# A change to a kernel

A Trainium2 kernel in raw Bass. Each change is traced through the code before it is run; then its result is given, and at the end why.

## The inputs

From the reference program:

~~~python
D_MODEL = 1024
BATCH = 1
SEQ = 512
DEPTH = 1
N_META = 16
ATTN_HEADS = 4
ATTN_HEAD_DIM = 64
ATTN_VALUE_DIM = 2 * ATTN_HEAD_DIM
ATTN_WIDTH = ATTN_HEADS * ATTN_VALUE_DIM
CONV_WIDTH = D_MODEL - ATTN_WIDTH
CONV_K = 3
MIX_WIDTH = ATTN_WIDTH + CONV_WIDTH
IN_PROJ_WIDTH = 3 * ATTN_WIDTH + 3 * CONV_WIDTH
N_EXPERTS = 16
EC_CAPACITY_FACTOR = 2
D_FF_EXPERT = 2 * D_MODEL
ROPE_THETA = 10000.0
Q_BLOCK = 128
NORM_EPS = 1e-6
DEPTH_2 = 2
CHUNK = 64
N_MEM = 256
N_A_LAYERS = DEPTH_2 // 2
N_B_LAYERS = DEPTH_2 - N_A_LAYERS
EPS = 1e-6
M_HEADS = 4
M_HEAD_DIM = D_MODEL // M_HEADS
M_WIDTH = M_HEADS * M_HEAD_DIM
CONV_W = 4
B_HEADS = 8
QK_NOPE = 128
QK_ROPE = 64
QK_HEAD = QK_NOPE + QK_ROPE
V_HEAD = 128
B_WIDTH = B_HEADS * V_HEAD
Q_LORA = 384
KV_LORA = 256
MEM_HEADS = 4
MEM_HEAD_DIM = 128
MEM_WIDTH = MEM_HEADS * MEM_HEAD_DIM
A_IN = 2 * M_WIDTH + 3 * M_WIDTH + 2 * M_HEADS + 2 * MEM_WIDTH
B_IN = Q_LORA + B_WIDTH + 2 * MEM_WIDTH
A_MIX = M_WIDTH + MEM_WIDTH
def setup_inputs(seed=0):
    out = dict(first_inputs(seed))
    for name, value in second_inputs(seed + 1).items():
        if name != "x":
            out[name + "_2"] = value
    return out
def setup_inputs(seed=0):
    import zlib
    import numpy as np
    out = dict(_drawn_inputs(seed))
    spreads = {}
    factors = {'lambda_q1': 8.0,
     'attn_subln_g': 4.578,
     'ffn_norm_g': 4.658,
     'a_norm_2': 6.581,
     'a_conv_b_2': 64.0,
     'a_ig_bias_2': 200.0,
     'a_h_norm_2': 8.0,
     'b_norm_2': 8.0,
     'b_q_lat_norm_2': 8.0,
     'b_q_gain_2': 8.0,
     'kv_norm_2': 8.0,
     'kv_lat_norm_2': 8.0,
     'k_gain_2': 8.0,
     'mem_norm_2': 8.0,
     'mem_q_gain_2': 8.0,
     'mem_k_gain_2': 8.0}
    for name, (base, spread) in spreads.items():
        noise = np.random.default_rng([zlib.crc32(name.encode()), seed]).standard_normal(out[name].shape)
        drawn = base * np.exp(spread * noise) if base else spread * noise
        out[name] = __import__('jax').numpy.asarray(drawn.astype(out[name].dtype))
    for name, factor in factors.items():
        out[name] = (out[name] * factor).astype(out[name].dtype)
    return out
~~~

## The kernel

This version passes the check below. Parts that the changes do not touch are left out, as marked.

~~~python
from contextlib import ExitStack
import numpy as np
import concourse.bass as bass
from concourse import mybir
F32 = mybir.dt.float32
F32R = mybir.dt.float32r
U32 = mybir.dt.uint32
ALU = mybir.AluOpType
ACT = mybir.ActivationFunctionType
AX = mybir.AxisListType
P = 128
D = 1024
KD = D // P
META = 16
SEQ = 512
# ... lines 16 to 27 left out
MEM = 256
MH, MDH = 4, 256
MW = MH * MDH
MEMH, MEMD = 4, 128
BH = 8
# ... lines 33 to 35 left out
NEG = -1.0e30
# ... lines 37 to 46 left out
def fixed_tables():
# ... lines 48 to 57 left out
    after = (i[:, None] > i[None, :])
    causal = np.where(i[None, :] > i[:, None], NEG, 0.0)
    chunk = np.where(i[None, :] // 64 > i[:, None] // 64, NEG, 0.0)
# ... lines 61 to 71 left out
        self.sem, self.count = sem, 0
# ... lines 73 to 81 left out
        self.stage, self.stage_sems, self.cooling, self.cleared = 0, [], [], []
        self.ps = ctx.enter_context(nc.psum_tensor("ps", [P, 8, 512], F32))
# ... lines 84 to 87 left out
        self.low_ring = self.ring_at + 6 * SLOT * 4
# ... lines 89 to 96 left out
        self.after = self.masks[:, 3 * P:4 * P]
        self.causal = self.masks[:, 4 * P:5 * P]
        self.chunk = self.masks[:, 5 * P:6 * P]
# ... lines 100 to 106 left out
        self.arena = self.keep_end
        self.dve_steps = Steps(self.lasting("dve_step"))
# ... lines 109 to 114 left out
        self.taken = 0
# ... lines 116 to 120 left out
    def sem(self, name):
        s = self.nc.alloc_semaphore(name)
        self.stage_sems.append(s)
        return s
# ... lines 125 to 134 left out
        self.cooling, self.cleared, self.stage_sems = self.cleared + self.stage_sems, [], []
        self.stage += 1
    def at(self, name, shape, offset, dt=F32):
# ... lines 138 to 143 left out
    def area(self, name, shape, offset, dt=F32):
        assert self.arena + offset + 4 * int(np.prod(shape[1:])) <= 229344, name
        return self.at(name, shape, self.arena + offset, dt)
# ... lines 147 to 210 left out
class SplitGemm:
    def __init__(self, m, name, jobs, slots, banks=8, bank_order=None, bank_waits=None):
        self.m, self.name, self.jobs, self.banks = m, name, jobs, banks
        self.bank_waits = bank_waits or {}
        bank_order = bank_order or range(banks)
        self.first, self.ns = m.taken, len(slots)
# ... lines 217 to 222 left out
        self.steps, self.place, self.units, self.first_unit = [], [], [], []
# ... lines 224 to 289 left out
        for wait in self.bank_waits.get(unit.bank, ()):
# ... lines 291 to 297 left out
    def multiply(self, pe, unit, w, a, first, last):
        job, u = self.jobs[unit.job], unit.u
        cols = self.block(unit.job)[2]
        for i, (x, y) in enumerate(((0, 0), (0, 1), (1, 0))):
            if job["kind"] == "features":
                lhs, rhs = w[:, x, u * P:min((u + 1) * P, cols)], a[:, y, 0:self.tokens(job)]
            else:
                t0, rows = job["tiles"][u]
                lhs, rhs = a[:, x, t0:t0 + rows], w[:, y, 0:cols]
            ins = pe.matmul(self.psum(unit), lhs, rhs, start=(first and i == 0), stop=(last and i == 2))
        return ins
    def products(self, pe, after=None, start=0, stop=None):
        for s in range(start, len(self.steps) if stop is None else stop):
            j, k = self.steps[s][0], self.place[s]
            job, n_units, k_tiles = self.jobs[j], self.main_units(j), self.block(j)[1]
            if k == 0 and "split_ready" in job:
                pe.wait_ge(*job["split_ready"])
            w, a = self.w_split[s % self.ns], self.split_of(s)
            self.wait_low(pe, s)
            for u in range(n_units):
                unit = self.units[self.first_unit[j] + u]
                if k == 0:
                    self.wait_bank(pe, unit)
                ins = self.multiply(pe, unit, w, a, k == 0, k == k_tiles - 1)
                if k == k_tiles - 1 and u < n_units - 1:
                    ins.then_inc(self.ready, 1)
            ins.then_inc(self.used, 1)
            for work in (after or {}).get(s, []):
                work()
# ... lines 327 to 343 left out
        for wait in self.jobs[j].get("ready", {}).get(k, ()):
# ... lines 345 to 361 left out
    def take(self, engine, unit):
        engine.wait_ge(*unit.done)
        ins = self.jobs[unit.job]["take"](None, unit.u, self.psum(unit))
        if ins is None:
            engine.sem_inc(self.out[unit.engine], 1)
        else:
            ins.then_inc(self.out[unit.engine], 1)
    def split(self, which, engine, after=None, start=0):
# ... lines 370 to 405 left out
class PairGemm(SplitGemm):
# ... lines 407 to 419 left out
    def multiply(self, pe, unit, w, a, first, last):
        psum, u = self.psum(unit), unit.u
        for i, (x, y) in enumerate(((0, 0), (0, 1), (1, 0))):
            for b in range(psum.shape[1]):
                if self.jobs[unit.job]["kind"] == "features":
                    lhs, rhs = w[:, x, u * P:(u + 1) * P], a[:, y, b * HALF1:(b + 1) * HALF1]
                else:
                    t0, rows = TILES1[2 * u + b]
                    lhs, rhs = a[:, x, t0:t0 + rows], w[:, y, :]
                ins = pe.matmul(psum[:, b, :], lhs, rhs, start=(first and i == 0), stop=(last and i == 2))
        return ins
class FeatureGemm:
    def __init__(self, m, name, kept, takes, pair, slots):
        self.m, self.kept, self.takes = m, kept, takes
        self.ns, self.n_steps = len(slots), 2 * len(takes)
# ... lines 435 to 438 left out
        self.units = []
# ... lines 440 to 472 left out
    def take(self, dve, u):
        dve.wait_ge(self.used, 2 * u + 2)
        self.takes[u](self.psum).then_inc(self.took, 1)
# ... lines 476 to 485 left out
def first_layer_stage(m, tok, hn, qk, v, raw, turns, rot_work, kept, slots, late_slots, mixed, names, at, start_at, scales_at,
                      out_slots, load_early, beside):
    others = len(m.stage_sems)
    nc, ps, dram = m.nc, m.ps, m.dram
# ... lines 490 to 557 left out
    units = [(h, t) for h in range(AH) for t in range(tail)] + [(None, tail)]
# ... lines 559 to 562 left out
    st = m.area("da_st", [P, 4, 8], at)
# ... lines 564 to 572 left out
    nu = len(units)
# ... lines 574 to 576 left out
    bank_waits = {i: [(s["exped"], 2 * nu)] for i in range(4)}
# ... lines 578 to 580 left out
    out = out_gemm(m, "out1", mixed, tok, TILES1, out_slots, ready, [4, 5, 6, 0, 1, 2, 3, 7], banks=7,
                   bank_waits=bank_waits)
# ... lines 583 to 585 left out
    with nc.Block() as block:
# ... lines 587 to 608 left out
        def _(pe):
# ... lines 610 to 637 left out
            def scores(u):
                h, t = units[u]
                if u:
                    pe.wait_ge(s["exped"], 2 * u)
                else:
                    pe.wait_ge(qk_turned, 1)
                    pe.wait_ge(g.out["dve"], 3)
                for a in range(2):
                    keys = slice(a * HALF1, (a + 1) * HALF1)
                    if h is not None:
                        for i in range(2):
                            d = slice(64 * i, 64 * i + 64)
                            ins = pe.matmul(ps[:, 2 * i + a, 0:HALF1], qk[d, h, t * P:(t + 1) * P], qk[d, AH + h, keys],
                                            start=True, stop=True)
                            if a == 1:
                                ins.then_inc(s["scored"], 1)
                        continue
                    t0 = TILES1[t][0]
                    for h_ in range(AH):
                        for i in range(2):
                            d = slice(64 * i, 64 * i + 64)
                            ins = pe.matmul(ps[group(h_), 2 * i + a, 0:HALF1], qk_rows[d, h_ * L1 + t0:h_ * L1 + t0 + 32],
                                            qk[d, AH + h_, keys], start=True, stop=True)
                            if a == 1 and h_ == AH - 1:
                                ins.then_inc(s["scored"], 1)
            def turn(u, tiles):
                if 0 in tiles:
                    pe.wait_ge(s["weights"], u + 1)
                    if u == 0:
                        pe.wait_ge(g.out["dve"], 4)
                elif u:
                    pe.wait_ge(s["o_ready"], u)
                for k in tiles:
                    k0, w = TILES1[k]
                    ins = pe.transpose(ps[0:w, 4 + k // 4, (k % 4) * P:(k % 4 + 1) * P], e[:, u % 3, 0, k0:k0 + w], m.ident)
                ins.then_inc(s["turned"], 1)
            def values(u):
                h, t = units[u]
                pe.wait_ge(s["pt_ready"], u + 1)
                for k in range(nt):
                    if h is not None:
                        ins = pe.matmul(ps[:, 5, 0:AV], pt[:, u % 2, k, :], v[:, k, h * AV:(h + 1) * AV],
                                        start=(k == 0), stop=(k == nt - 1))
                        continue
                    for h_ in range(AH):
                        ins = pe.matmul(ps[group(h_), 5, 0:AV], pt[:, u % 2, k, group(h_)],
                                        v[:, k, h_ * AV:(h_ + 1) * AV], start=(k == 0), stop=(k == nt - 1))
                ins.then_inc(s["summed"], 1)
# ... lines 686 to 718 left out
        def _(act):
# ... lines 720 to 727 left out
            def take_turned(u):
                act.wait_ge(s["turned"], 2 * u + 1)
                nc.scalar.activation(pt[:, u % 2, 0:4, :], ps[:, 4, :].rearrange("p (k c) -> p k c", k=4), ACT.Copy)
            def take_last_turned(u):
                w = TILES1[-1][1]
                act.wait_ge(s["turned"], 2 * u + 2)
# ... lines 734 to 736 left out
            def take_values(u):
                h, t = units[u]
                act.wait_ge(s["summed"], u + 1)
                nc.scalar.activation(o[:, t, h or 0, :], ps[:, 5, 0:AV], ACT.Copy,
                                     scale=st[:, u % 4, 4:5]).then_inc(s["o_ready"], 1)
            def squares():
                act.wait_ge(n1["cleared"], 1)
# ... lines 744 to 752 left out
            def exp_lambda():
                act.wait_ge(sums, 2)
                nc.scalar.activation(ls[:, 2:4], ls[:, 0:2], ACT.Exp).then_inc(lambda_exps, 1)
# ... lines 756 to 775 left out
            act.wait_ge(s["squared"], nu)
# ... lines 777 to 779 left out
        def _(dve):
            step = m.dve_steps.on(dve)
            def turn(n):
                dve.wait_ge(swapped[n % 2], 4 * 16 * (n // 2 + 1))
                nc.vector.tensor_tensor(rot_work[:, n % 2, :], rot_work[:, n % 2, :], turns[:, 1, :],
                                        ALU.mult).then_inc(rot_taken, 1)
                step(nc.vector.tensor_tensor(qk[:, n, :], qk[:, n, :], turns[:, 0, :], ALU.mult))
                dve.wait_ge(rot_taken, n + 1)
                nc.vector.tensor_tensor(qk[:, n, :], qk[:, n, :], rot_work[:, n % 2, :], ALU.add).then_inc(rot_added, 1)
                dve.wait_ge(rot_added, n + 1)
                if n == 7:
                    dve.sem_inc(qk_turned, 1)
            def combine(u):
                b = u % 3
                of = lambda c, w=1: st[:, u % 4, c:c + w]
                dve.wait_ge(s["exped"], 2 * u + 2)
# ... lines 796 to 809 left out
            def maxima(u):
                for i in range(2):
                    dve.wait_ge(s["scored"], 2 * u + i + 1)
                    nc.vector.tensor_reduce(st[:, u % 4, i:i + 1], ps[:, pair(i), 0:HALF1],
                                            AX.XY, ALU.max, negate=True).then_inc(s["maxed"], 1)
            def take_tokens():
# ... lines 816 to 819 left out
                for t in order:
                    t0, n = TILES1[t]
                    for half in range(2):
                        dve.wait_ge(n1["turned"], u + 1)
# ... lines 824 to 862 left out
            nc.vector.memset(ss[:], 1.0).then_inc(s["cleared"], 1)
            nc.vector.memset(stage[:], 0.0).then_inc(n1["cleared"], 1)
            dve.wait_ge(s["cleared"], 1)
            dve.wait_ge(n1["cleared"], 1)
# ... lines 867 to 908 left out
        def _(pool):
# ... lines 910 to 932 left out
            for u in range(nu):
                pool.wait_ge(s["scored"], 2 * u + 2)
# ... lines 935 to 955 left out
def out_gemm(m, name, mixed, x, tiles, slots, ready=None, order=None, **banks):
    def take(c):
        def f(step, u, psum):
            to = x[0:tiles[u][1], u, c * 512:(c + 1) * 512]
            return m.nc.vector.tensor_tensor(to, psum, to, ALU.add)
        return f
# ... lines 962 to 967 left out
class KeptGemm(SplitGemm):
# ... lines 969 to 990 left out
    def high_of(self, act, s):
# ... lines 992 to 996 left out
        if s >= self.ns:
            act.wait_ge(self.used, s - self.ns + 1)
        self.m.nc.scalar.activation(self.w_split[s % self.ns][:, 0, :], self.weights(s), ACT.Copy).then_inc(self.high, 1)
# ... lines 1000 to 1011 left out
class MemoryKeys:
    def __init__(self, m, name, layer, rows, keys, banks, at):
# ... lines 1014 to 1018 left out
        self.turned, self.ready = m.sem(f"{name}_turned"), m.sem(f"{name}_ready")
# ... lines 1020 to 1042 left out
    def turn(self, pe):
        pe.wait_ge(self.scaled, 2 * MEMH)
        for pair in range(2):
            for h in range(2):
                for t in range(2):
                    c = (2 * h + t) * P
                    ins = pe.transpose(self.m.ps[:, self.banks[pair], c:c + P], self.head(t, 2 * pair + h), self.m.ident)
            ins.then_inc(self.turned, 1)
    def take(self, act):
        act.wait_ge(self.turned, 2)
        for pair in range(2):
            self.m.nc.scalar.activation(self.keys[:, 2 * pair:2 * pair + 2, :].rearrange("p h t -> p (h t)"),
                                        self.m.ps[:, self.banks[pair], :], ACT.Copy,
                                        scale=self.m.col("mem_k", self.layer)).then_inc(self.ready, 1)
def memory_rows(m, mem_x, mem_split, at):
    nc, ps = m.nc, m.ps
# ... lines 1059 to 1062 left out
    scaled, turned = m.sem("mem_scaled"), m.sem("mem_turned")
# ... lines 1064 to 1068 left out
    def on_tensor(pe):
        def turn(pair):
            pe.wait_ge(scaled, 2)
            if pair:
                pe.wait_ge(low, 2 * pair)
            for k in range(2):
                for t in range(2):
                    f = 2 * pair + k
                    ins = pe.transpose(ps[:, 7, k * MEM + t * P:k * MEM + (t + 1) * P], mem_x[:, t, f * P:(f + 1) * P],
                                       m.ident)
            ins.then_inc(turned, 1)
        return {FIRST + 2 * pair: [lambda pair=pair: turn(pair)] for pair in range(4)}
    def on_scalar(act):
# ... lines 1082 to 1092 left out
        def highs(pair):
            act.wait_ge(turned, pair + 1)
# ... lines 1095 to 1123 left out
def router_stage(m, h, w, w_loaded, mem_split, mk_rows, mv, ht, normed, small, slots, first_rows, xg):
    nc, ps = m.nc, m.ps
# ... lines 1126 to 1129 left out
    st = m.area("router_st", [P, 3, 8], small + 320)
    afft = m.area("router_afft", [P, SETS, L1], small + 416)
    at = small + 416 + 4 * SETS * L1
# ... lines 1133 to 1147 left out
    def take(dst):
        def f(step, u, psum):
            if dst is mk_rows:
                nc.scalar.wait_ge(resid_stored, 16 * nt)
                nc.scalar.wait_ge(s["normed"], nt)
            return nc.scalar.activation(dst[:, u, :], psum, ACT.Copy)
        return f
# ... lines 1155 to 1159 left out
    with nc.Block() as block:
# ... lines 1161 to 1180 left out
        def _(pe):
            def turn(t):
                n = TILES1[t][1]
                for half in range(2):
                    u = 2 * t + half
                    if u >= 3:
                        pe.wait_ge(s["evicted"], u - 2)
                    for k in range(4):
                        f = 4 * half + k
                        ins = pe.transpose(ps[:, 4 + u % 3, k * P:k * P + n], h[0:n, t, f * P:(f + 1) * P],
                                           m.ident[0:n, 0:n])
                    ins.then_inc(s["turned"], 1)
# ... lines 1193 to 1201 left out
            def turn_scores():
# ... lines 1203 to 1206 left out
                ins.then_inc(s["turned_scores"], 1)
# ... lines 1208 to 1217 left out
        def _(act):
            for i in range(NS):
                g.high_of(act, i)
            act.wait_ge(s["cleared"], 1)
# ... lines 1222 to 1229 left out
            nc.scalar.activation(aff[:], aff[:], ACT.Exp).then_inc(s["exped"], 1)
# ... lines 1231 to 1244 left out
        def _(dve):
            step = m.dve_steps.on(dve)
            nc.vector.memset(ss[:], 1.0).then_inc(s["cleared"], 1)
            step(nc.vector.memset(aff[:], 0.0))
            for u in range(2 * nt):
                t, half = divmod(u, 2)
                t0, n = TILES1[t]
                dve.wait_ge(s["turned"], u + 1)
# ... lines 1253 to 1273 left out
            nc.vector.tensor_tensor(aff[:], aff[:], spread(st[:, 0, 0:nt], NE), ALU.subtract).then_inc(s["shifted"], 1)
            dve.wait_ge(s["exped"], 1)
            step(nc.vector.tensor_reduce(st[:, 1, 0:nt], aff[:], AX.X, ALU.add))
            step(nc.vector.reciprocal(st[:, 2, 0:nt], st[:, 1, 0:nt]))
            nc.vector.tensor_tensor(aff[:], aff[:], spread(st[:, 2, 0:nt], NE), ALU.mult).then_inc(s["weighed"], 1)
            dve.wait_ge(s["turned_scores"], 1)
# ... lines 1280 to 1305 left out
class FinalWork:
    def __init__(self, m, x, gained, r, hn, mem_split, mk_rows, mv, weights, grow, numbers, y_split, hot, row, junks, at,
# ... lines 1308 to 1316 left out
        def take(dst):
            return lambda step, u, psum: m.nc.scalar.activation(dst[:, u, :], psum, ACT.Copy)
        jobs = [dict(kind="tokens", act=None, split=lambda k: mem_split[:, k], tiles=TILES2[:2], engine="act",
                     take=take(dst), early=True) for dst in (mk_rows, mv)]
# ... lines 1321 to 1323 left out
    def load(self, sp):
        m = self.m
        sp.dma_start(self.numbers[:], m.dram["numbers"].to_broadcast([CAP, SEQ])).then_inc(self.s["numbered"], 16)
# ... lines 1327 to 1330 left out
    def on_tensor(self, pe):
        m, s, ps = self.m, self.s, self.m.ps
# ... lines 1333 to 1343 left out
        def turn(u):
            t, half = divmod(u, 2)
            pe.wait_ge(s["normed"], t + 1)
            if u >= 2:
                pe.wait_ge(s["evicted"], u - 1)
            if u == 0:
                pe.wait_ge(s["summed"], 4)
            for k in range(4):
                f = 4 * half + k
                ins = pe.transpose(ps[:, 4 + u % 2, k * P:(k + 1) * P], self.x[:, t, f * P:(f + 1) * P], m.ident)
            ins.then_inc(s["turned"], 1)
# ... lines 1355 to 1360 left out
    def on_scalar(self, act):
# ... lines 1362 to 1379 left out
        act.wait_ge(s["cleared"], 1)
# ... lines 1381 to 1403 left out
    def on_vector(self, dve):
        m, s, g, ss, r, nc = self.m, self.s, self.g, self.ss, self.r, self.m.nc
        step = m.dve_steps.on(dve)
        nc.vector.memset(ss[:], 1.0).then_inc(s["cleared"], 1)
# ... lines 1408 to 1413 left out
        dve.wait_ge(s["cleared"], 1)
# ... lines 1415 to 1442 left out
        for u in range(8):
            half = u % 2
            dve.wait_ge(s["turned"], u + 1)
# ... lines 1446 to 1451 left out
def experts_stage(m, at, memory, final, rows_in, xg, mk):
    nc, ps = m.nc, m.ps
# ... lines 1454 to 1472 left out
    turned = m.sem("ex_hidden_turned")
# ... lines 1474 to 1497 left out
    with nc.Block() as block:
# ... lines 1499 to 1522 left out
        def _(pe):
            first_unit = 0
            def products(n, e, banks, parts, k0, start, stop):
                pe.wait_ge(low_done, e * PIECES + (n + 1))
                w = [x[:, n % NSPLIT, :].rearrange("p (k c) -> p k c", k=2) for x in (m.high, m.low_part)]
                for k in range(2):
                    for a, b in ((0, 0), (0, 1), (1, 0)):
                        for c in range(2):
                            ins = pe.matmul(ps[0:CAP, banks + c, :], parts[a][:, k0 + k, :],
                                            w[b][:, k, c * 512:(c + 1) * 512],
                                            start=start and k == 0 and a == b == 0,
                                            stop=stop and k == 1 and a == 1)
                ins.then_inc(used, 1)
# ... lines 1536 to 1545 left out
            def turn(unit):
                for k in range(KD):
                    ins = pe.transpose(ps[:, 6 + k // 4, (k % 4) * CAP:(k % 4 + 1) * CAP],
                                       hid[:, k * P:(k + 1) * P], m.ident[0:CAP, 0:CAP])
                ins.then_inc(turned, 1)
# ... lines 1551 to 1583 left out
        def _(act):
# ... lines 1585 to 1598 left out
            def take_turned(unit, part=h_part[0]):
                act.wait_ge(turned, unit + 1)
# ... lines 1601 to 1726 left out
        def _(pool):
# ... lines 1728 to 1744 left out
                wait_counted(pool, x_turned, e + 2, pool_passed)
                gather(e + 3)
                scatter(e)
                scattered(e)
            scatter(NE - 2)
            scattered(NE - 2)
# ... lines 1751 to 1757 stand in the diff
    scored = m.sem(f"{name}_scored")
    maxed = m.sem(f"{name}_maxed")
    exped = m.sem(f"{name}_exped")
    ready = m.sem(f"{name}_ready")
    turned = m.sem(f"{name}_turned")
    pt_ready = m.sem(f"{name}_pt_ready")
# ... lines 1764 to 1777 stand in the diff
            out.send(sp, 0)
            store(sp, out)
# ... lines 1780 to 1791 stand in the diff
                    pe.wait_ge(pt_ready, u - 1)
                for s in range(units[u]["width"] // P):
                    ins = pe.transpose(ps[:, 3 + u % 2, s * P:(s + 1) * P], probs[:, u % NB, s * P:(s + 1) * P],
                                       m.ident)
                ins.then_inc(turned, 1)
            def values(u):
                pe.wait_ge(pt_ready, u + 1)
                if u >= 2:
                    pe.wait_ge(taken, u - 1)
                vs = units[u]["values"]
                for s, v in enumerate(vs):
# ... lines 1803 to 1825 stand in the diff
            def norm(u):
                w = units[u]["width"]
                dve.wait_ge(exped, u + 1)
                step(nc.vector.reciprocal(st[:, u % NB, 2:3], st[:, u % NB, 1:2]))
                p = probs[:, u % NB, 0:w]
                nc.vector.tensor_scalar(p, p, st[:, u % NB, 2:3], None, ALU.mult).then_inc(ready, 1)
            def take(u):
# ... lines 1833 to 1843 stand in the diff
                    out.lows(dve, split_at[u])
# ... lines 1845 to 1853 stand in the diff
                        act.wait_ge(summed, n - 1)
                    nc.scalar.activation(pt[:, n % 2, 0:w], ps[:, 3 + n % 2, 0:w],
                                         ACT.Copy).then_inc(pt_ready, 1)
                if u < nu:
                    w = units[u]["width"]
# ... lines 1859 to 1871 stand in the diff
class PackGemm(SplitGemm):
    def place_splits(self, slots):
        self.w_split = [self.m.at(f"{self.name}_w{i}", [P, 2, 256], at, F32R) for i, at in enumerate(slots)]
    @staticmethod
    def tokens(job):
        return SEQ
# ... lines 1878 to 1890 left out
    def multiply(self, pe, unit, w, a, first, last):
        psum, u = self.psum(unit), unit.u
        if self.jobs[unit.job]["kind"] == "features":
            for i, (x, y) in enumerate(((0, 0), (0, 1), (1, 0))):
# ... lines 1895 to 1905 left out
def mixing_stage(m, hn, qk, v, y, mq, mk, mv, x, gained, r, at, out_slots, beside):
    nc, ps = m.nc, m.ps
# ... lines 1908 to 1918 left out
    probs = low("ma_probs", [P, 3, MEM], 5120)
# ... lines 1920 to 1979 left out
        return dict(kind=kind, act=hn, engine="act", take=take, early=True, spread=1)
# ... lines 1981 to 1986 left out
    MQ, MZ, QK, V, Z = 2, 3, 5, 13, 17
# ... lines 1988 to 1993 left out
    bank_waits = {unit.bank: [(g.out["act"], unit.count)] for unit in g.units[-3:]}
    bank_waits.update({3: [(s["y_taken"], 8)], 4: [(s["y_taken"], 8)], 5: [(s["p_ready"], 16)]})
# ... lines 1996 to 1998 left out
    out = out_gemm(m, "out2", y, x, TILES2, out_slots, ready, banks=6, bank_order=[5, 4, 3] + last_banks,
                   bank_waits=bank_waits)
# ... lines 2001 to 2005 left out
    def taken(j):
# ... lines 2007 to 2010 left out
    units = [(h, t) for h in range(MH) for t in range(4)]
# ... lines 2012 to 2018 left out
    with nc.Block() as block:
# ... lines 2020 to 2029 left out
        def _(pe):
# ... lines 2031 to 2037 left out
            def turn_gates():
                pe.wait_ge(*taken(0))
# ... lines 2040 to 2052 left out
            def decays(h):
# ... lines 2054 to 2056 left out
                else:
                    pe.wait_ge(s["exped"], 4 * h)
# ... lines 2059 to 2065 left out
            def scores(u):
                h, t = units[u]
                if u == 0:
                    pe.wait_ge(s["ma_pt_ready"], 16)
                else:
                    pe.wait_ge(s["p_ready"], u)
                if t == 0:
                    pe.wait_ge(s["silu_done"], NQK)
                for k in range(2):
                    ins = pe.matmul(ps[:, 5, 0:(t + 1) * P], qk[:, 2 * h + k, t * P:(t + 1) * P],
                                    qk[:, 8 + 2 * h + k, 0:(t + 1) * P], start=(k == 0), stop=(k == 1))
                ins.then_inc(s["scored"], 1)
            def turn(u):
                pe.wait_ge(s["p_ready"], u + 1)
                if u == 0:
                    pe.wait_ge(s["ma_exped"], 16)
                else:
                    pe.wait_ge(s["pt_ready"], u)
                for i in range(units[u][1] + 1):
                    ins = pe.transpose(ps[:, 6, i * P:(i + 1) * P], p[:, u % 2, i * P:(i + 1) * P], m.ident)
                ins.then_inc(s["turned"], 1)
            def values(u):
                h, t = units[u]
                pe.wait_ge(s["pt_ready"], u + 1)
                if u == 0:
                    pe.wait_ge(s["ma_taken"], 16)
                    pe.wait_ge(*taken(Z - 1))
                else:
                    pe.wait_ge(s["h_ready"], u)
                for i in range(t + 1):
                    ins = pe.matmul(ps[:, 7, 0:MDH], pt[:, u % 2, i * P:(i + 1) * P],
                                    v[:, i, h * MDH:(h + 1) * MDH], start=(i == 0), stop=(i == t))
                ins.then_inc(s["summed"], 1)
            def turn_h(h):
                pe.wait_ge(s["scaled"], h + 1)
                pe.wait_ge(s["exped"], 4 * min(h + 3, MH))
# ... lines 2102 to 2150 left out
        def _(act):
# ... lines 2152 to 2155 left out
            def gate_exp():
                act.wait_ge(s["abs_ready"], 1)
                nc.scalar.activation(tmp[:, 1, :], tmp[:, 0, :], ACT.Exp, scale=-1.0).then_inc(s["exp_ready"], 1)
# ... lines 2159 to 2161 left out
            def squares_mq():
                act.wait_ge(*taken(MQ))
# ... lines 2164 to 2185 left out
            def exps(h, j):
# ... lines 2187 to 2195 left out
                nc.scalar.activation(e[:, h % 2, c + j, :], ps[:, 3, j * P:(j + 1) * P], ACT.Exp,
                                     bias=peak[:, h % 2, 1, j:j + 1]).then_inc(s["exped"], 1)
            def take_turned(u):
                w = (units[u][1] + 1) * P
                act.wait_ge(s["turned"], u + 1)
# ... lines 2201 to 2238 left out
        def _(dve):
# ... lines 2240 to 2245 left out
            def gates_in():
                gb = lambda k: m.gate_bias[:, MH * k:MH * (k + 1)].unsqueeze(1).to_broadcast([P, 4, MH])
                dve.wait_ge(s["gates_turned"], 1)
                turned = ps[:, 7, 0:8 * MH].rearrange("p (t g) -> p t g", t=4)
# ... lines 2250 to 2285 left out
            def open_gate(n):
                dve.wait_ge(s["tanh_ready"], n + 1)
                dve.wait_ge(*taken(Z + 2 * (n // 2)))
# ... lines 2289 to 2296 left out
            def ma_norm(u):
                dve.wait_ge(s["ma_exped"], u + 1)
                step(nc.vector.reciprocal(mst[:, u % 4, 2:3], mst[:, u % 4, 1:2]))
                ts(probs[:, u % 3, :], probs[:, u % 3, :], mst[:, u % 4, 2:3], None, ALU.mult).then_inc(s["ma_ready"], 1)
            def ma_take(u):
                h, t = divmod(u, 4)
                dve.wait_ge(s["ma_summed"], u + 1)
                if u == 0:
                    dve.wait_ge(*taken(MZ + 1))
# ... lines 2306 to 2315 left out
            def maxima(h):
                dve.wait_ge(s["decayed"], h + 1)
                if h >= 2:
                    dve.wait_ge(s["exped"], 4 * (h - 1))
# ... lines 2320 to 2334 left out
            def weigh(u):
                h, t = units[u]
                w, c = (t + 1) * P, t * (t + 1) // 2
                dve.wait_ge(s["exped"], u + 1)
                dve.wait_ge(s["scored"], u + 1)
                if u >= 2:
                    dve.wait_ge(s["turned"], u - 1)
# ... lines 2342 to 2416 left out
def latent_stage(m, x, xt, kt, kpt, qt, qpt, v, y, mqt, slots):
    nc, ps = m.nc, m.ps
    NB = BH // 2
# ... lines 2420 to 2425 left out
    mq = m.area("mq3", [P, 4, MEMH, MEMD], 65536)
# ... lines 2427 to 2442 left out
    at = 106496
# ... lines 2444 to 2454 left out
    scales = m.low("row_scales", [P, SEQ], 30720)
    r = {name: m.sem("row_" + name) for name in
         "turned act_took dve_took act_squared squared root inverse diagonal spread spread_taken scaled".split()}
    bank_of = lambda u: ps[:, u, :].rearrange("p (k c) -> p k c", k=4)
# ... lines 2459 to 2471 left out
    k_root, q_root, mq_root = m.sem("k_root"), m.sem("q_root"), m.sem("mq_root")
    k_inverse, q_inverse, mq_inverse = m.sem("k_inverse"), m.sem("q_inverse"), m.sem("mq_inverse")
    k_scaled, q_scaled, mq_scaled = m.sem("k_scaled"), m.sem("q_scaled"), m.sem("mq_scaled")
# ... lines 2475 to 2481 stand in the diff
        if name == "act":
            return nc.scalar.activation(to, src, ACT.Copy)
        return nc.vector.tensor_copy(to, src)
# ... lines 2485 to 2490 left out
    def take_mq(step, u, psum):
        return copy("act", mq[:, u].rearrange("p g w -> p (g w)"), psum)
# ... lines 2493 to 2509 left out
        return dict(kind=kind, act=act, tiles=TILES2, engine=name, take=take, early=True, **more)
# ... lines 2511 to 2520 left out
    KVA, QLA, KVB, QUP, MQ = 0, 1, 2, 2 + NB, 2 + 2 * NB
    def taken_at(j):
        return g.units[g.first_unit[j]].place
    def taken(j):
        last = g.units[g.first_unit[j] + g.main_units(j) - 1]
        return g.out[last.engine], last.count
    def used_after(j):
        return g.used, sum(1 for i, _ in g.steps if i <= j)
    def add(work, s, f):
        work.setdefault(s, []).append(f)
    with nc.Block() as block:
# ... lines 2532 to 2538 left out
        def _(pe_):
            def turn_rows():
                for u in range(8):
# ... lines 2542 to 2544 left out
                    ins.then_inc(r["turned"], 1)
# ... lines 2546 to 2577 left out
            def turn_q(c):
                pe_.wait_ge(q_scaled, c + 1)
                pe_.wait_ge(q_pe, c + 1)
                if c == 0:
                    pe_.wait_ge(k_taken, NB)
                else:
                    pe_.wait_ge(q_taken, c)
# ... lines 2585 to 2591 left out
            def turn_mq(h):
                if h == 0:
                    pe_.wait_ge(mq_scaled, 1)
                    pe_.wait_ge(q_taken, NB)
# ... lines 2596 to 2612 left out
        def _(act):
            def take_rows(units):
                for u in units:
                    act.wait_ge(r["turned"], u + 1)
                    nc.scalar.activation(place_of(u), bank_of(u), ACT.Copy).then_inc(r["act_took"], 1)
# ... lines 2618 to 2631 left out
            def norm_lat():
                act.wait_ge(*taken(KVA))
# ... lines 2634 to 2643 left out
            def norm_ql():
                act.wait_ge(*taken(QLA))
# ... lines 2646 to 2655 left out
            def squares_k(c):
                act.wait_ge(*taken(KVB + c))
# ... lines 2658 to 2663 left out
            def take_k(c):
                act.wait_ge(k_turned, c + 1)
                for i in range(2):
                    nc.scalar.activation(kt[:, 2 * c + i, :], ps[:, 5 + i, :], ACT.Copy, scale=m.col("k_nope"))
                nc.scalar.activation(kpt[:, c, :], ps[:, 7, :], ACT.Copy).then_inc(k_taken, 1)
            def squares_q(c):
                act.wait_ge(*taken(QUP + c))
# ... lines 2671 to 2674 left out
                act.wait_ge(q_summed, c + 1)
                nc.scalar.activation(qss[:, 1], qss[:, 0], ACT.Sqrt, bias=m.eps[:, 0:1]).then_inc(q_root, 1)
            def take_turned_q(c):
                act.wait_ge(q_turned, c + 1)
# ... lines 2679 to 2687 stand in the diff
            def root_mq():
                act.wait_ge(mq_summed, 1)
                nc.scalar.activation(ms[:, 1], ms[:, 0], ACT.Sqrt, bias=m.eps[:, 0:1]).then_inc(mq_root, 1)
            def take_turned_mq(h):
# ... lines 2692 to 2701 left out
            for c in range(NB):
# ... lines 2703 to 2705 left out
            for c in range(NB):
                add(work, taken_at(QUP + c), lambda c=c: squares_q(c))
                add(work, taken_at(QUP + c) + 2, lambda c=c: root_q(c))
                add(work, taken_at(QUP + c) + 7, lambda c=c: take_turned_q(c))
# ... lines 2710 to 2717 left out
        def _(dve):
            step = m.dve_steps.on(dve)
            tt, ts, stt = nc.vector.tensor_tensor, nc.vector.tensor_scalar, nc.vector.scalar_tensor_tensor
            def take_rows(units):
                for u in units:
                    dve.wait_ge(r["turned"], u + 1)
                    nc.vector.tensor_copy(place_of(u), bank_of(u)).then_inc(r["dve_took"], 1)
# ... lines 2725 to 2757 left out
            def rotate_k():
                dve.wait_ge(tables, 1)
                dve.wait_ge(*taken(KVA))
# ... lines 2761 to 2812 left out
            def rotate_q(c):
                if c >= 2:
                    dve.wait_ge(q_turned, c - 1)
                else:
                    dve.wait_ge(k_turned, NB)
# ... lines 2818 to 2841 left out
            for c in range(NB):
                add(work, taken_at(KVB + c) + 1, lambda c=c: sums_k(c))
                add(work, taken_at(KVB + c) + 2, lambda c=c: finish_k(c))
            for c in range(NB):
                add(work, taken_at(QUP + c) + 1, lambda c=c: sums_q(c))
                add(work, taken_at(QUP + c) + 2, lambda c=c: finish_q(c))
                add(work, taken_at(QUP + c) + (1 if c else 2), lambda c=c: rotate_q(c))
                add(work, taken_at(QUP + c) + 3, lambda c=c: scale_pe(c))
            add(work, taken_at(MQ) + 1, sums_mq)
            add(work, taken_at(MQ) + 2, inverse_mq)
            g.split("dve", dve, work)
        @block.gpsimd
        def _(pool):
# ... lines 2855 to 2861 stand in the diff
                tt(xt[:, k, :], xt[:, k, :], scales[:], ALU.mult).then_inc(r["scaled"], 1)
            for c in range(NB):
# ... lines 2864 to 2872 stand in the diff
            scale(mq[:], ms[:, 2]).then_inc(mq_scaled, 1)
def two_blocks(nc, dram):
    with ExitStack() as ctx:
# ... lines 2876 to 2879 left out
        m.arena = m.keep_end
        m.xhat = nc.dram_tensor("xhat_scratch", [L1, D], F32, kind="Internal").ap()
        m.resid = nc.dram_tensor("resid_scratch", [L1, D], F32, kind="Internal").ap()
        def columns(w, widths, start=0):
            k = w.shape[0] // P
            for c in widths:
                m.blocks.append((w[:, start:start + c], k, c))
# ... lines 2887 to 2897 left out
        for start, width in MIXING:
# ... lines 2899 to 2935 left out
        at = 20480 + 2 * feat + 10240
# ... lines 2937 to 2955 left out
        mk = [m.area(f"mk{l}", [P, MEMH, MEM], 16384 + 8192 * l) for l in range(2)]
# ... lines 2957 to 2976 left out
        hn = m.low("hn2", [P, KD, SEQ], 0)
        mk_rows = m.area("mk_rows1", [P, 2, MEMH * MEMD], 24576)
        experts_stage(m, 62464, memory, (x, gained, roots, hn, mem_split, mk_rows, mv[1],
                                         [(memory[i], m.memory_loaded[i], 16) for i in range(2)], grow, numbers),
                      rows_in, xg, (mk_rows0, mk[0]))
        m.close()
        qk = m.low("qk2", [P, 16, SEQ], 16384)
        v = m.area("v2", [P, 4, MW], 32768)
        y = m.area("y2", [P, 12, SEQ], 49152)
        mq = m.area("mq2", [P, 4, MEMH * MEMD], 73728)
        work = 81920
        mixing_stage(m, hn, qk, v, y, mq, mk[0], mv[0], x, gained, roots, work,
                     [m.low_ring + 16384 + 8192 * i for i in range(3)], memory_keys(m, mk_rows, mk[1], 32768))
        m.close()
        work_slots = [m.arena + 81920 + 8192 * i for i in range(3)]
        xt = m.low("xt", [P, KD, SEQ], 0)
        kt = m.low("kt3", [P, BH, SEQ], 16384)
        qt = m.low("qt3", [P, BH, SEQ], 32768)
        mqt = m.area("mqt3", [P, MEMH, SEQ], 16384)
# ... lines 2996 to 3011 stand in the diff
            sp.wait_ge(g.out["dve"], 4)
            sp.dma_start(out[:, :, 0:512], x[:, :, 0:512]).then_inc(result_stored, 16)
            for t in range(4):
                sp.wait_ge(g.out["dve"], 5 + t)
                sp.dma_start(out[:, t, 512:], x[:, t, 512:]).then_inc(result_stored, 16)
            sp.wait_ge(result_stored, 16 * 5)
        attention_stage(m, "ba", units, m.low_ring - m.arena, y, x, [m.arena + at for at in (98304, 16384, 24576)],
                        store_result)
        m.close()
INPUTS = ["x", "meta_tokens", "mix_norm_g", "w_in", "conv_w", "lambda_q1", "lambda_k1", "lambda_q2", "lambda_k2",
          "attn_subln_g", "w_out", "ffn_norm_g", "w_router", "w_gate", "w_up", "w_down", "final_norm_g", "mem_2",
          "positions_2", "a_norm_2", "a_w_in_2", "a_conv_w_2", "a_conv_b_2", "a_ig_bias_2", "a_fg_bias_2",
          "a_h_norm_2", "a_w_out_2", "b_norm_2", "b_w_in_2", "b_q_lat_norm_2", "b_w_q_up_2", "b_q_gain_2",
          "b_w_out_2", "kv_norm_2", "w_kv_a_2", "kv_lat_norm_2", "w_kv_b_2", "k_gain_2", "mem_norm_2",
          "mem_w_kv_2", "mem_q_gain_2", "mem_k_gain_2"]
def kernel(**inputs):
# ... lines 3028 to 3039 left out
    dram["out"] = nc.dram_tensor("out_0", (1, SEQ, D), _mybir.dt.float32, kind="ExternalOutput").ap()
# ... lines 3041 to 3043 left out
~~~

## The check

Each version is built for the chip and then run in the instruction-level simulator with its race detector on. The run must end, and the outputs must be finite and agree with the reference within bounds. A version can fail by a data race, a semaphore race, a deadlock, NaN or inf, wrong values, a read of memory that it has not written, or a refusal by the build. The simulator fills memory that was never written with NaN and refuses most reads of bytes that still belong to an earlier tile. The race detector takes semaphore waits and drains, with what follows from them, as order. Queue order serves between TensorE's matmuls and transposes, except in the row-tile case below; on another engine it does not order a compute instruction's write after an earlier compute instruction's read, whatever the distance. It also counts as data races, when nothing orders them, two engines on one PSUM bank and 32-partition quadrant, reads included; two matmuls from different row tiles of one tiling mode into one bank and quadrant; and two Pool instructions in which different Q7 cores both read or both write the same 16 partitions, the cores being counted from each operand's start partition. A wait on an engine's compute instruction covers its earlier compute instructions. Most reads of SBUF or PSUM bytes last written under another tensor's name are refused, padding included.

## Change 1, to the kernel above

~~~diff
--- before.py
+++ after.py
@@ -1751,7 +1751,7 @@
             final.g.pool_lows(pool)
 def attention_stage(m, name, units, at, y, x, out_slots, store):
     nc, ps = m.nc, m.ps
-    NB = 5
+    NB = 6
     probs = m.area(f"{name}_probs", [P, NB, 512], at)
     pt = m.area(f"{name}_pt", [P, 2, 512], at + 2048 * NB)
     st = m.area(f"{name}_st", [P, NB, 4], at + 2048 * (NB + 2))
@@ -1764,14 +1764,16 @@
     summed = m.sem(f"{name}_summed")
     taken = m.sem(f"{name}_taken")
     nu = len(units)
-    whole = {k: [(taken, 16 + 4 * (k + 1))] for k in range(BH)}
-    bank_waits = {u % 3: [(exped, u + 1)] for u in range(nu - 3, nu)}
+    score_banks = (0, 1, 2, 7)
+    bank_of = lambda u: score_banks[u % 4]
+    whole = {k: [(taken, 16 + 8 * (k // 2 + 1))] for k in range(BH)}
+    bank_waits = {bank_of(u): [(exped, u + 1)] for u in range(nu - 4, nu)}
     bank_waits.update({i: [(pt_ready, nu)] for i in (3, 4)})
     bank_waits.update({i: [(taken, nu)] for i in (5, 6)})
     out = out_gemm(m, "out3", y, x, TILES2, out_slots, whole, banks=8,
-                   bank_order=[7] + [u % 3 for u in range(nu - 3, nu)] + [3, 4, 5, 6],
+                   bank_order=[bank_of(u) for u in range(nu - 4, nu)] + [3, 4, 5, 6],
                    bank_waits=bank_waits)
-    split_at = {nu - 4 + 2 * i: i for i in range(out.ns)}
+    split_at = {nu - 15 + 4 * i: i for i in range(out.ns)}
     with nc.Block() as block:
         @block.sync
         def _(sp):
@@ -1780,12 +1782,16 @@
         @block.tensor
         def _(pe):
             def scores(u):
-                if u >= 3:
-                    pe.wait_ge(exped, u - 2)
-                for i, (lhs, rhs) in enumerate(units[u]["scores"]):
-                    ins = pe.matmul(ps[:, u % 3, 0:units[u]["width"]], lhs, rhs,
-                                    start=(i == 0), stop=(i == len(units[u]["scores"]) - 1))
-                ins.then_inc(scored, 1)
+                if u >= 4:
+                    pe.wait_ge(exped, u - 3)
+                lhs, rhs = units[u]["scores"]
+                alone = "turned" not in units[u]
+                ins = pe.matmul(ps[:, bank_of(u), 0:units[u]["width"]], lhs, rhs, start=True, stop=alone)
+                if alone:
+                    ins.then_inc(scored, 1)
+            def turned_scores(u):
+                lhs, rhs = units[u]["turned"]
+                pe.matmul(ps[:, bank_of(u), 0:units[u]["width"]], lhs, rhs, start=False, stop=True).then_inc(scored, 1)
             def turn(u):
                 pe.wait_ge(ready, u + 1)
                 if u >= 2:
@@ -1803,23 +1809,33 @@
                     ins = pe.matmul(ps[:, 5 + u % 2, 0:P], v, pt[:, u % 2, s * P:(s + 1) * P],
                                     start=(s == 0), stop=(s == len(vs) - 1))
                 ins.then_inc(summed, 1)
-            for u in range(nu + 4):
-                if u < nu:
+            for u in range(nu + 5):
+                if u < nu and "turned" not in units[u]:
                     scores(u)
-                if 3 <= u < nu + 3:
-                    turn(u - 3)
-                if u >= 4:
-                    values(u - 4)
-                if u == nu:
+                elif u < nu and u % 2 == 0:
+                    scores(u)
+                    scores(u + 1)
+                elif u < nu:
+                    turned_scores(u - 1)
+                    turned_scores(u)
+                if 4 <= u < nu + 4:
+                    turn(u - 4)
+                if u == nu + 2:
+                    out.products(pe, start=1, stop=2)
+                if u >= 5:
+                    values(u - 5)
+                if u == nu + 1:
                     out.products(pe, stop=1)
-            out.products(pe, start=1)
+                if u == nu + 3:
+                    out.products(pe, start=2, stop=3)
+            out.products(pe, start=3)
         @block.vector
         def _(dve):
             step = m.dve_steps.on(dve)
             def head(u):
                 w = units[u]["width"]
                 dve.wait_ge(scored, u + 1)
-                s = ps[:, u % 3, 0:w]
+                s = ps[:, bank_of(u), 0:w]
                 if units[u]["mask"] is not None:
                     step(nc.vector.tensor_tensor(s[:, w - P:w], s[:, w - P:w], units[u]["mask"], ALU.add))
                 nc.vector.tensor_reduce(st[:, u % NB, 0:1], s, AX.X, ALU.max, negate=True).then_inc(maxed, 1)
@@ -1833,11 +1849,11 @@
                 dve.wait_ge(summed, u + 1)
                 y = units[u]["y"]
                 nc.vector.tensor_tensor(y, ps[:, 5 + u % 2, 0:P], y, ALU.mult).then_inc(taken, 1)
-            for u in range(nu + 5):
+            for u in range(nu + 6):
                 if u < nu:
                     head(u)
-                if u >= 5:
-                    take(u - 5)
+                if u >= 6:
+                    take(u - 6)
                 if 1 <= u <= nu:
                     norm(u - 1)
                 if u in split_at:
@@ -1845,9 +1861,9 @@
             out.split("dve", dve, start=out.ns)
         @block.scalar
         def _(act):
-            for u in range(nu + 3):
-                if u >= 3:
-                    n = u - 3
+            for u in range(nu + 4):
+                if u >= 4:
+                    n = u - 4
                     w = units[n]["width"]
                     act.wait_ge(turned, n + 1)
                     if n >= 2:
@@ -1859,13 +1875,13 @@
                     act.wait_ge(maxed, u + 1)
                     if u >= NB:
                         act.wait_ge(turned, u - NB + 1)
-                    nc.scalar.activation(probs[:, u % NB, 0:w], ps[:, u % 3, 0:w], ACT.Exp,
+                    nc.scalar.activation(probs[:, u % NB, 0:w], ps[:, bank_of(u), 0:w], ACT.Exp,
                                          bias=st[:, u % NB, 0:1], accum_out=st[:, u % NB, 1:2]).then_inc(exped, 1)
                 if u in split_at:
                     out.highs(act, split_at[u])
             out.split("act", act, start=out.ns)
 def memory_units(mq, mk, mv, y):
-    return [dict(scores=[(mq[:, h, t * P:(t + 1) * P], mk[:, h, :])], width=MEM, mask=None,
+    return [dict(scores=(mq[:, h, t * P:(t + 1) * P], mk[:, h, :]), width=MEM, mask=None,
                  values=[mv[:, s, h * P:(h + 1) * P] for s in range(MEM // P)],
                  y=y[:, 8 + h, t * P:(t + 1) * P])
             for h in range(MEMH) for t in range(4)]
@@ -2475,7 +2491,6 @@
     k_pe, q_pe = m.sem("k_pe"), m.sem("q_pe")
     k_turned, q_turned, mq_turned = m.sem("k_turned"), m.sem("q_turned"), m.sem("mq_turned")
     k_taken, q_taken, mq_taken = m.sem("k_taken"), m.sem("q_taken"), m.sem("mq_taken")
-    cleared = m.sem("qpt_cleared")
     def engine(name):
         return nc.scalar if name == "act" else nc.vector
     def copy(name, to, src):
@@ -2679,9 +2694,9 @@
                 for i in range(2):
                     nc.scalar.activation(qt[:, 2 * c + i, :], ps[:, 5 + i, :], ACT.Copy, scale=m.col("q_nope"))
             def take_turned_pe(c):
-                act.wait_ge(cleared, 1 if c == 0 else 2)
-                nc.scalar.activation(qpt[0:64, 2 * c, :], ps[0:64, 7, :], ACT.Copy)
-                nc.scalar.activation(qpt[64:128, 2 * c + 1, :], ps[64:128, 7, :], ACT.Copy).then_inc(q_taken, 1)
+                if c == 2:
+                    act.wait_ge(*used_after(QUP + NB - 1))
+                nc.scalar.activation(qpt[:, c, :], ps[:, 7, :], ACT.Copy).then_inc(q_taken, 1)
             def squares_mq():
                 act.wait_ge(*taken(MQ))
                 nc.scalar.activation(mq_junk[:], mq[:], ACT.Square, scale=MEMD ** -0.5).then_inc(mq_squared, 1)
@@ -2855,7 +2870,6 @@
             tt = nc.gpsimd.tensor_tensor
             def scale(x, r):
                 return tt(x, x, r.unsqueeze(3).to_broadcast(list(x.shape)), ALU.mult)
-            nc.gpsimd.memset(qpt[:, 0:2, :], 0.0).then_inc(cleared, 1)
             pool.wait_ge(r["spread_taken"], 1)
             pool.wait_ge(g.low, g.low_count(2 * KD))
             for k in range(KD):
@@ -2864,9 +2878,6 @@
                 pool.wait_ge(k_inverse, c + 1)
                 scale(kn[c % 2][:], ks[:, 2]).then_inc(k_scaled, 1)
             for c in range(NB):
-                if c == 2:
-                    pool.wait_ge(*used_after(QUP + NB - 1))
-                    nc.gpsimd.memset(qpt[:, 2:BH, :], 0.0).then_inc(cleared, 1)
                 pool.wait_ge(q_inverse, c + 1)
                 scale(q[c % 2][:, :, :, 0:NOPE], qss[:, 2]).then_inc(q_scaled, 1)
             pool.wait_ge(mq_inverse, 1)
@@ -2996,16 +3007,18 @@
         v = m.area("v3", [P, 4, BH, NOPE], 32768)
         y = m.area("y3", [P, 12, SEQ], 49152)
         kpt = m.area("kpt", [P, BH // 2, SEQ], 73728)
-        qpt = m.area("qpt", [P, BH, SEQ], 81920)
+        qpt = m.area("qpt", [P, BH // 2, SEQ], 81920)
         latent_stage(m, x, xt, kt, kpt, qt, qpt, v, y, mqt, m.gaps + [m.arena + 98304])
         m.close()
         units = memory_units(mqt, mk[1], mv[1], y)
-        for hd in range(BH):
+        for two in range(BH // 2):
             for t in range(4):
-                c, w = slice(t * P, (t + 1) * P), (t + 1) * P
-                units.append(dict(scores=[(qt[:, hd, c], kt[:, hd, 0:w]), (qpt[:, hd, c], kpt[:, hd // 2, 0:w])],
-                                  width=w, mask=m.chunk, values=[v[:, s, hd, :] for s in range(t + 1)],
-                                  y=y[:, hd, c]))
+                for i in range(2):
+                    hd, d = 2 * two + i, slice(64 * i, 64 * i + 64)
+                    c, w = slice(t * P, (t + 1) * P), (t + 1) * P
+                    units.append(dict(scores=(qt[:, hd, c], kt[:, hd, 0:w]), turned=(qpt[d, two, c], kpt[d, two, 0:w]),
+                                      width=w, mask=m.chunk, values=[v[:, s, hd, :] for s in range(t + 1)],
+                                      y=y[:, hd, c]))
         result_stored = m.sem("result_stored")
         def store_result(sp, g):
             out = dram["out"][0].rearrange("(t p) d -> p t d", p=P)
~~~

### Trace

1. The diff, hunk by hunk.
   - `NB = 6`: `probs` becomes [P, 6, 512], `pt` moves to `at + 12288`, and `st` becomes [P, 6, 4] at `at + 16384`.
   - `score_banks = (0, 1, 2, 7)`: scores rotate over four banks. `whole`, `bank_waits`, `bank_order` and `split_at` follow.
   - PE: `scores` issues one K=128 matmul. `turned_scores` adds a K=64 matmul per head of a pair. Turns lag by 4 and values by 5, and three out steps are interleaved.
   - DVE: `take` lags by 6. ACT: the copy into `pt` lags by 4, and exp reads `bank_of(u)`.
   - `memory_units`: a tuple in place of a list.
   - Latent stage: semaphore `cleared` and both Pool memsets go, and `qpt` is copied whole on all partitions.
   - `two_blocks`: `qpt` becomes [P, 4, SEQ], and units interleave two heads.

2. Unit order and `whole`. There are 16 memory units and 32 head units, so nu = 48. Head hd, block t is unit 16 + 8*(hd//2) + 2t + hd%2. Heads 0 and 1 end at unit 23, so `taken` must be 24, and `16 + 8 * (k // 2 + 1)` gives 24 for k = 0, 1. For k = 7 it gives 48. This closes.

3. Does the new PE loop order the scores properly? At u = 16, `scores(16)` waits exped 13 and `scores(17)` waits 14. Their banks 0 and 1 were last used by units 12 and 13, so the counts are exact. At u = 17, `turned_scores(16)` then `turned_scores(17)` increment `scored` to 17 and 18 in unit order. At u = 46, `scores(47)` waits exped 44, and bank 7 was last used by unit 43. The last pair is finished at u = 47.

4. Can the early `scores(u + 1)` deadlock? At u = 18 it waits exped 16, that is unit 15. ACT's iteration 15 first needs turned 12 (unit 11), which PE issues at its iteration 15. `maxed` 16 needs DVE head(15), and DVE's iteration 14 before it includes `take(8)`, whose values are issued at PE iteration 13. All precede PE iteration 18, so no cycle.

5. Row tiles: `qpt[d, two, c]` with d = 0:64 goes to bank_of(even u), and d = 64:128 to bank_of(odd u). For 16 and 17 these are banks 0 and 1, so the two row tiles never share a bank. The K=128 matmul with start=True precedes in the same bank, and the K=64 one with start=False adds; the two are of different tiling modes. Operand partitions agree on both sides (`qpt[d]`, `kpt[d]`). No conflict shows.

6. `qpt` without memsets: head 2c used rows 0:64 and head 2c+1 rows 64:128, with the rest zero. Now both halves of ps bank 7 are copied to `qpt[:, c, :]`, and the matmul reads just its half. All 128 partitions are written for c = 0..3. Old `qpt[:, 2:BH]` began 4096 bytes in, and so does new c = 2. The wait `used_after(QUP + NB - 1)` moves from Pool to ACT directly. ACT waited for the same condition through `cleared` 2, so this adds no dependency. No `cleared` wait remains in the printed latent lines.

7. Out-projection: `split_at` is {33: 0, 37: 1, 41: 2}. At DVE iteration 33, `take(27)` gives taken 28, against 24 for k = 0; at 41 taken is 36, against 32 for k = 2. Slots at arena + 16384 and arena + 24576 overlay `mqt` and `mk1`. Writing them at iteration 37 or later comes after maxed or scored 38, which covers the memory matmuls. Banks 0, 1, 2, 7 carry waits exped 45 to 48, and the first products are issued at u = 49, after all scores. This closes.

8. `probs` and `pt` reuse: exp of unit u waits turned u - 5, covering unit u - 6 in slot u % 6. `pt[:, n % 2]` waits summed n - 1. Both close.

9. Placement of the stage buffers. The call passes `m.low_ring - m.arena`, and `area` adds `self.arena`, so the base is the absolute address `low_ring`. Before: probs 0..10240, pt 10240..14336, st 14336..14416. After: probs 6*2048 = 12288, so 0..12288; pt 12288..16384; st 16384..16480 (6*4*4 = 96 bytes).

10. What lives at `low_ring + 16384`? `xt = m.low("xt", [P, KD, SEQ], 0)` takes 8*512*4 = 16384 bytes, at 0..16384. `kt = m.low("kt3", [P, BH, SEQ], 16384)` takes 16384..32768. The body of `low` is left out. Its base is indicated by the mixing stage: its out slots are at `m.low_ring + 16384 + 8192 * i`, which matches `qk2` at low offset 16384, whose space is retired toward the end of that stage. Likewise the old 14416 bytes fit in `xt`, which is dead in attention. With the base at `low_ring`, `st` now sits on `kt[:, 0, 0:24]`.

11. Is `kt[:, 0]` still live? Units 16, 17 and on read `kt[:, hd, 0:w]`. Unit 16 (hd = 0, t = 0) reads `kt[:, 0, 0:128]`, whose first 24 floats are the bytes of `st`. Before it, `head(0)` has written `st[:, 0, 0:1]`, exp `st[:, 0, 1:2]` and norm `st[:, 0, 2:3]`. `scores(16)` waits exped 13, so slots of units 0..12 are certainly written by then: all six slots.

12. How does it surface? The matmul of unit 16 reads bytes last written under `ba_st` through the name `kt3`, which is refused. The collision also lacks order: DVE may write `st` for units 13 to 15 while PE reads `kt`, a race of the same origin. Were neither reported, keys 0 to 23 of head 0 would hold maxima and sums, hence wrong values. The refusal needs no particular schedule.

13. Weighing: the pairing, banks, waits and `qpt` copy all hold. The one fault is the 96 bytes of `st` past the 16384 bytes of `xt`, onto live keys. It rests on `low` being based at `low_ring`, which the printed offsets support. The forecast is a refused read at unit 16, with a race as the nearest alternative.

Verdict before the run: it reads memory that it has not written, or goes out of bounds (chance of passing: 17 in 100).

### Result

The version failed with a data race.

~~~text
RaceCondition: Single-core race (core 0)
READ(kt3_11049) without proper synchronization with prior op WRITE(ba_st_13265) which is DVE instruction #1898, but this READ is only synchronized with DVE instructions through #1897.
Prior Instruction I-14249 : DVE Reciprocal wait:S[ba_exped]>=14 out=[dt.float32@ba_st_13265_set+6:[[24, 128], [1, 1]]] in=[dt.float32@ba_st_13265_set+5:[[24, 128], [1, 1]]]  update:S[dve_step]++1
Current Instruction I-13407 :  PE Matmult wait:S[ba_exped]>=13 out=[dt.float32@ps_set:[[4096, 128], [1, 128]]] in=[dt.float32@kt3_11049_set:[[4096, 128], [1, 128]], dt.float32@qt3_11050_set:[[4096, 128], [1, 128]]] start_tensor_calc=True stop_tensor_calc=False tile_size=(128, 128) tile_position=(0, 0) 
~~~

## Trying a fix

Steps 9 to 12 found it. The message's DVE Reciprocal (ba_exped >= 14) is norm(13), writing st[:, 1, 2:3], or set+6. The PE Matmult (ba_exped >= 13) is scores(16), reading kt[:, 0, 0:128]. st needs bytes that are dead here; halving qpt freed some.

~~~diff
--- before.py
+++ after.py
@@ -1755,5 +1755,5 @@
     probs = m.area(f"{name}_probs", [P, NB, 512], at)
     pt = m.area(f"{name}_pt", [P, 2, 512], at + 2048 * NB)
-    st = m.area(f"{name}_st", [P, NB, 4], at + 2048 * (NB + 2))
+    st = m.area(f"{name}_st", [P, NB, 4], 90112)
     scored = m.sem(f"{name}_scored")
     maxed = m.sem(f"{name}_maxed")
~~~

qpt now ends at 81920 + 8192 = 90112, so the 96 bytes of st end at 90208, below the out slot at 98304. The old qpt reached 98304, so no other live attention tile should lie there. probs and pt end at 16384, just below kt. Each column of st is written before it is read. The remaining risk is a later fault in the interleaved output steps, which the first run may not have reached. Chance of passing: 86 in 100.

The patched version passed the check.

The pass confirms that `st` at 90112 lies on no bytes the check still needs, and that the interleaved output steps run clean; the patched version was not run on a chip. The patch cures the fault: it adds no wait and gives up no overlap and no part of the change, `NB = 6` included. The cost is a fixed offset in `attention_stage`, which the printed code calls once. The body of `low` is left out, so that `kt` begins where `pt` ends is inferred from printed offsets; the message, which sets a write of `ba_st` against a read of `kt3`, bears the shared base out. Column 3 of `st` is neither written nor read.

## Why change 1 failed

A tile placed by offset must end before the next live tile: no wait in the attention stage can make `st` and live keys share bytes. With `NB = 5`, `st` lay at 14336 to 14416, inside `xt`, dead by then; that protected the passing kernel.

A chip would be harmed (not run): 18 of the keys 0 to 23 of head 0 are overwritten with maxima, sums and reciprocals.

The trace in hindsight. Steps 9 to 11 found the overlap and the very matmul. Step 12 chose the wrong first report: "The refusal needs no particular schedule." It assumed that the refused read is reported before the race, without comparing the two. Step 12 itself said that the collision "also lacks order", yet treated only the refusal as certain. The lack of order is equally independent of the schedule: the waits of PE up to `scores(16)` reach `exped` 13 and `taken` 9, while `norm(13)` needs `exped` 14 and follows `take(8)` in the DVE loop.

Step 11 is right that the slots of units 0 to 12 are written by then: `exped` 13 covers the exps, and `values(10)`, issued before `scores(16)`, waits `taken` 9, that is `take(8)`, which follows `norm(12)` in the DVE loop. Step 12's "keys 0 to 23" is too many, since column 3 of a slot is never written: 18 of those keys are hit. The 24 and 48 of step 2 hold, and the patched version showed no second fault.

To carry over. When a constant that sizes one buffer also sets the offset of the next, add up the bytes against the live tensor behind it. If the overlapping write runs before the read and no wait or drain orders the two, weigh the data race ahead of a refused read.
